# A change to a kernel

A Trainium2 kernel in Tile for eight cores. Each change is traced through the code before it is run; then its result is given, and at the end why.

## The inputs

From the reference program:

~~~python
D_MODEL = 2048
BATCH = 1
SEQ = 512
DEPTH = 1
POOL_WINDOWS = (2, 4, 8, 16)
POOL_GROUPS = 4
POOL_GROUP_DIM = D_MODEL // 16
POOL_WIDTH = POOL_GROUPS * POOL_GROUP_DIM
GDN_HEAD_DIM = 128
GDN_HEADS = (3 * D_MODEL // 8) // GDN_HEAD_DIM
GDN_WIDTH = GDN_HEADS * GDN_HEAD_DIM
GDN_CONV = 4
GDN_CHUNK = 64
LRU_BLOCK_DIM = 128
LRU_WIDTH = D_MODEL - POOL_WIDTH - GDN_WIDTH
LRU_BLOCKS = LRU_WIDTH // LRU_BLOCK_DIM
LRU_CONV = 4
LRU_C = 8.0
IN_SIZES = (POOL_WIDTH, GDN_WIDTH, GDN_WIDTH, GDN_WIDTH, GDN_WIDTH, GDN_HEADS, GDN_HEADS, LRU_WIDTH, LRU_WIDTH)
IN_COLS = POOL_WIDTH + 4 * GDN_WIDTH + 2 * GDN_HEADS + 2 * LRU_WIDTH
D_FF = 3 * D_MODEL
FFN_CONV = 3
EPS = 1e-6
kernel_name = 'hymba_pool_gdn_rglru_convffn'
~~~

The reference program's inputs, by name, type and shape, before any split over the cores:

~~~text
x: bfloat16 [1, 512, 2048]
norm1_w: bfloat16 [1, 2048]
w_in: bfloat16 [1, 2048, 5132]
pool_w: bfloat16 [1, 4, 128, 128]
pool_b: bfloat16 [1, 4, 128]
pool_scale: bfloat16 [1, 512]
gdn_conv_w: bfloat16 [1, 4, 2304]
gdn_a_log: bfloat16 [1, 6]
gdn_dt_bias: bfloat16 [1, 6]
gdn_norm_w: bfloat16 [1, 128]
lru_conv_w: bfloat16 [1, 4, 768]
lru_conv_b: bfloat16 [1, 768]
lru_wa: bfloat16 [1, 6, 128, 128]
lru_ba: bfloat16 [1, 768]
lru_wx: bfloat16 [1, 6, 128, 128]
lru_bx: bfloat16 [1, 768]
lru_lambda: bfloat16 [1, 768]
w_out: bfloat16 [1, 2048, 2048]
norm2_w: bfloat16 [1, 2048]
ffn_up: bfloat16 [1, 2048, 12288]
ffn_conv_w: bfloat16 [1, 3, 6144]
ffn_down: bfloat16 [1, 6144, 2048]
final_norm_w: bfloat16 [2048]
~~~

## The kernel

This version passes the check below. Parts that the changes do not touch are left out, as marked.

~~~python
import numpy as np
import ml_dtypes
from concourse import mybir
import concourse.bass as bass
from concourse.mybir import AluOpType as A, ActivationFunctionType as F
BF = mybir.dt.bfloat16
F32 = mybir.dt.float32
GROUPS = [list(range(8))]
ALL8 = ("core_a", "core_b", "hbm")
LEVELS = (1, 2, 4, 8, 16, 32, 64)
EPS = 1e-6
def input_shard_spec():
# ... lines 13 to 18 left out
def const_tables():
    p = np.arange(128)[:, None]
    q = np.arange(128)[None, :]
    ident = (p == q)
    cb1 = np.stack([ident, p <= q], 1).astype(ml_dtypes.bfloat16)
    masks = []
    for b in LEVELS:
        masks.append(((p // b) % 2 == 0) & (q // b == p // b + 1))
    for b in LEVELS[:-1]:
        masks.append(((q // b) % 2 == 0) & (p // b == q // b + 1))
    cb2 = np.stack(masks, 1).astype(ml_dtypes.bfloat16)
# ... lines 30 to 40 stand in the diff
        absel[h, h, 0] = 1
        absel[6 + h, h, 1] = 1
    band = np.zeros((8, 128, 3, 256))
    for c in range(8):
        w, base, t0 = (2, 4, 8, 16)[c % 4], 192 * (c // 4), 256 * (c // 4)
# ... lines 46 to 49 left out
    return dict(cb1=cb1, cb2=cb2, sel=sel.astype(ml_dtypes.bfloat16), m16=m16, absel=absel,
                band=band.astype(ml_dtypes.bfloat16))
def kernel(tc, ins, outs):
    nc = tc.nc
    out = outs[0][0]
    V, S, G, T = nc.vector, nc.scalar, nc.gpsimd, nc.tensor
    dma = nc.sync.dma_start
    tabs = {k: nc.inline_tensor(v, name="tab_" + k) for k, v in const_tables().items()}
    pid = nc.sync.partition_id()
    h6 = pid % 6
# ... lines 60 to 63 left out
    win = ins["w_in"][0].rearrange("(k p) f -> p k f", p=128)
    up = ins["ffn_up"][0].rearrange("(k p) f -> p k f", p=128)
# ... lines 66 to 69 left out
    ):
        cnt = [0]
        def bank(i, dtype=F32, shape=None):
            cnt[0] += 1
            if shape is None:
                shape = [128, 512] if dtype == F32 else [128, 1024]
            return pp.tile(shape, dtype, name="bk%d_%d" % (i, cnt[0]), tag="bank%d" % i)
        rot = [0]
        def mm(dtype=F32, shape=None):
            rot[0] = (rot[0] + 1) % 4
            return bank(rot[0], dtype, shape)
        kt = lambda shape, dtype, name: keep.tile(shape, dtype, name=name, tag=name)
        cb1 = kt([128, 2, 128], BF, "cb1")
        ident, trib = cb1[:, 0, :], cb1[:, 1, :]
        ones = kt([128, 128], BF, "ones")[:]
        onesf = kt([128, 128], F32, "onesf")[:]
        sel = kt([128, 4, 64], BF, "sel")
        m16 = kt([64, 64], F32, "m16")
        absel = kt([12, 2], F32, "absel")
# ... lines 89 to 94 left out
        PT = kt([128, 25], F32, "PT")
        y2_all = kt([128, 16, 512], BF, "y2_all")
        yl_all = y2_all[:, 0:8]
        yp_all = y2_all[:, 8:12].rearrange("p a f -> p (a f)").rearrange("p (r t) -> p r t", r=8)
        n2r = kt([2, 128], BF, "n2r")
        yg_all = kt([128, 8, 512], BF, "yg_all")
        x1_all = [kt([128, 8, 512], BF, "x1_all%d" % m) for m in range(2)]
        ss_all = kt([8, 512], F32, "ss_all")
        xr64 = kt([64, 8, 256], BF, "xr64")
        xo = kt([64, 8, 256], BF, "xo")
        wout = kt([128, 16, 256], BF, "wout")
        upw = [[kt([128, 16, 256], BF, "upw%d_%d" % (gv, i)) if i < 1 else None for i in range(3)] for gv in range(2)]
        x1T = kt([128, 2, 512], BF, "x1T")
        early_cm = tc.sbuf_pool(name="early", bufs=1, reuse_waits="tile")
        early = early_cm.__enter__()
# ... lines 110 to 117 stand in the diff
        wb = {n: et([128, 16, 128], BF, "w_" + n) for n in ("q", "k", "v", "xr")}
        cb2 = et([128, 13, 128], BF, "cb2")
        band = et([128, 3, 256], BF, "band")
        poolw = et([128, 128], BF, "poolw")
# ... lines 122 to 127 left out
        xin = ins["x"][0]
        for h in range(2):
            dma(out=xt[64 * h:64 * h + 64, :], in_=xin[:, 1024 * h:1024 * h + 1024])
        S.dma_start(out=cb1[:], in_=tabs["cb1"][:, :, :])
        S.dma_start(out=n1r[:], in_=ins["norm1_w"][0].rearrange("(k p) -> k p", p=128))
        S.preload_act_table_set("natural_log_exp_and_others")
        c0 = 128 * h6
        dma(out=wab[:], in_=win[:, :, 3584:3596])
        dma(out=wb["k"][:], in_=win[:, :, bass.ds(1280 + 128 * h6, 128)])
        dma(out=prmA[0:12, :], in_=ins["gdn_conv_w"][0].rearrange("t (j h c) -> t j h c", j=3, c=128)[:, :, bass.ds(h6, 1), :].rearrange("t j a c -> (t j a) c"))
        dma(out=prmA[12:16, :], in_=ins["lru_conv_w"][0][:, bass.ds(c0, 128)])
        dma(out=absel[:], in_=tabs["absel"][:, bass.ds(h6, 1), :].rearrange("p a b -> p (a b)"))
        dma(out=alog[:, 0:1], in_=ins["gdn_a_log"][0:1, bass.ds(h6, 1)].partition_broadcast(128).rearrange("p a b -> p (a b)"))
        dma(out=alog[:, 1:2], in_=ins["gdn_dt_bias"][0:1, bass.ds(h6, 1)].partition_broadcast(128).rearrange("p a b -> p (a b)"))
        def load_up(gv, i, t):
            dma(out=t[:], in_=up[:, :, bass.ds(6144 * gv + 256 * i + 768 * pid, 256)])
        def load_w(name, src):
            wb[name] = et([128, 16, 128], BF, "w_" + name)
            dma(out=wb[name][:], in_=src)
        G.memset(onesf, 1.0)
        G.memset(ones, 1.0)
# ... lines 149 to 151 left out
        V.memset(eps_t[:, 2:3], float(np.log(0.5)))
        V.memset(eps_t[:, 3:4], float(np.log(128.0 ** -0.5)))
        eps1, one1, lnhalf, lnq, eps4 = (eps_t[:, i:i + 1] for i in range(5))
        cc_cm = tc.collective(
            replica_groups=GROUPS,
            shared_outs=[hT[0][:], hT[1][:], rs[:], ab_all[:], xo[:], yl_all, yp_all, yg_all[:], x1_all[0][:], x1_all[1][:], ss_all[:]],
# ... lines 158 to 160 left out
        def bcast(dst, src, **kw):
            s = next(sems)
            inc = cc.remote_dma_broadcast_einops(dst, src, remote_sem=s, **kw)
            cc.wait_inc(s, inc, acquire=[dst])
# ... lines 165 to 170 left out
        S.activation(sq[:], xt[:], F.Square, accum_out=ssx[:])
        V.tensor_tensor(fold[:], ident[:, 0:64], ident[:, 64:128], A.add)
        pst = [bank(6, BF), bank(4, BF)]
        pn = bank(5, BF)
        for b in range(8):
            T.transpose(pst[b // 4][:, 128 * (b % 4):128 * (b % 4) + 128], xt[:, 128 * b:128 * b + 128], ident)
            if b == 3:
                T.transpose(pn[:, 0:16], n1r[:], ident[0:16, 0:16])
# ... lines 179 to 183 left out
        for i in range(2):
            bcast(hT[i][:], hTm[i][:].rearrange("p b h r -> p (b h) r"), repeat="R p k f -> S p R k f")
        V.tensor_scalar(fss[:], fold[:], ssx[:], None, A.mult)
        pss0 = bank(5)
        T.matmul(pss0[:, 0:64], lhsT=onesf, rhs=fss[:], start=True, stop=True)
        S.activation(lrs[:], pss0[:, 0:64], F.Ln, scale=1.0 / 2048, bias=eps1)
        S.activation(rso[:], lrs[:], F.Exp, scale=-0.5)
        bcast(rs[:], rso[:], repeat="R p f -> S p R f")
        psab = bank(7)
        for k in range(16):
            T.matmul(psab[0:12, 0:64], lhsT=wab[:, k, :], rhs=hTm[(k % 8) // 4][:, k % 4, k // 8, :], start=(k == 0), stop=(k == 15))
        abm = et([12, 64], F32, "abm")
# ... lines 196 to 215 stand in the diff
        dg = et([128, 16, 128], BF, "dg")
        for j in (1, 0, 2):
            for t in range(4):
                V.tensor_scalar(dg[:, 4 * j + t, :], ident, PA[:, 3 * t + j:3 * t + j + 1], None, A.mult)
        for t in range(4):
            V.tensor_scalar(dg[:, 12 + t, :], ident, PA[:, 12 + t:13 + t], None, A.mult)
        col = lambda i: PT[:, i:i + 1]
        raw = {}
        for n in ("k", "q", "v", "xr"):
            raw[n] = et([128, 515], BF, "raw_" + n)
            G.memset(raw[n][:, 0:3], 0.0)
        pj = {}
        korder = [k for i in range(2) for k in range(16) if (k % 8) // 4 == i]
        def proj_part(n, a, b):
            if a == 0:
                pj[n] = mm()
            for i in range(a, b):
                k = korder[i]
                T.matmul(pj[n][:], lhsT=wb[n][:, k, :], rhs=hT[(k % 8) // 4][:, :, (k % 4) * 2 + k // 8, :], start=(i == 0), stop=(i == 15))
        def evac_raw(n):
            V.tensor_tensor(raw[n][:, 3:515], pj[n][:], rsf, A.mult)
        pcv_ = {}
        def conv4(name, j):
            p = mm()
            for t in range(4):
# ... lines 241 to 253 stand in the diff
            dma(out=wout[:], in_=ins["w_out"][0].rearrange("(k p) f -> p k f", p=128))
            dma(out=n2r[:], in_=ins["norm2_w"][0].rearrange("(k p) -> k p", p=128)[bass.ds(2 * pid, 2), :])
            dma(out=sel[:], in_=tabs["sel"][:, :, :])
# ... lines 257 to 281 stand in the diff
            for i in range(a, b):
                k = korder[i]
                T.matmul(pj["pool"][:, 0:320], lhsT=wb["pool"][:, k, :], rhs=hT[(k % 8) // 4][:, bass.ds(3 * thalf, 5), (k % 4) * 2 + k // 8, :],
                         start=(i == 0), stop=(i == 15))
# ... lines 286 to 293 stand in the diff
                units[ui[0]]()
                ui[0] += 1
        proj_part("k", 0, 12)
        gs = et([128, 20, 4], F32, "gs")
        gb = et([128, 3, 4], BF, "gb")
        gcol = lambda i: gs[:, i, :]
# ... lines 300 to 309 stand in the diff
        V.tensor_copy(al[:, 0:2], alog[:])
        S.activation(al[:, 2:3], al[:, 0:1], F.Exp)
        V.tensor_scalar(al[:, 3:4], al[:, 2:3], -1.0, None, A.mult)
        V.tensor_scalar(gcol(XA), pabv[:, :, 0], al[:, 1:2], None, A.add)
        V.tensor_scalar(gcol(NB), pabv[:, :, 1], -1.0, 80.0, A.mult, A.min)
        V.tensor_scalar(gcol(XN), gcol(XA), -1.0, None, A.mult)
        V.tensor_tensor(gcol(AB), gcol(XA), gcol(XN), A.max)
        S.activation(gcol(E1), gcol(AB), F.Exp, scale=-1.0)
        S.activation(gcol(EB), gcol(NB), F.Exp)
        S.activation(gcol(L1), gcol(E1), F.Ln, bias=one1)
        S.preload_act_table_set("silu_and_others")
        V.scalar_tensor_tensor(gcol(SPL), gcol(XA), 0.0, gcol(L1), A.max, A.add)
        V.tensor_scalar(gcol(GG), gcol(SPL), al[:, 3:4], None, A.mult)
        V.tensor_copy(gb[:, 0, :], gcol(GG))
        V.tensor_copy(gcol(GH), gb[:, 0, :])
        V.tensor_tensor(gb[:, 1, :], gcol(GG), gcol(GH), A.subtract)
# ... lines 326 to 333 stand in the diff
        for i in range(2):
            T.matmul(pg[:, 4:8], lhsT=ones, rhs=gb[:, i, :], start=(i == 0), stop=(i == 1))
        pgr = bank(6)
        for n in range(4):
            for i in range(2):
                T.matmul(pgr[:, 128 * n:128 * n + 128], lhsT=gb[:, i, n:n + 1].to_broadcast([128, 128]), rhs=trib, start=(i == 0), stop=(i == 1))
        pbr = bank(7)
# ... lines 341 to 346 stand in the diff
        def l2norm_a(n, src, bk):
            sqt = et([128, 512], BF, "sqt_" + n)
            V.tensor_tensor(sqt[:], src[:], src[:], A.mult)
            pss = bank(bk) if bk is not None else mm()
            T.matmul(pss[:], lhsT=ones, rhs=sqt[:], start=True, stop=True)
            return pss
        def l2norm_b(n, src, pss, eps, b=None):
            lnt = et([128, 512], F32, "lnt_" + n)
            S.activation(lnt[:], pss[:], F.Ln, bias=eps)
            rk = et([128, 512], BF, "rk_" + n)
            if b is None:
                S.activation(rk[:], lnt[:], F.Exp, scale=-0.5)
            else:
                S.activation(rk[:], lnt[:], F.Exp, scale=-0.5, bias=b)
# ... lines 361 to 367 stand in the diff
        for n in range(4):
            V.tensor_scalar(dla[:, n, :], pgr[:, 128 * n:128 * n + 128], gs[:, GC, n:n + 1], 0.0, A.subtract, A.max)
        for n in range(4):
            V.tensor_scalar(dua[:, n, :], pgr[:, 128 * n:128 * n + 128], gs[:, GC, n:n + 1], 0.0, A.subtract, A.min)
        DU = et([128, 4, 128], BF, "DU")
        DL = et([128, 4, 128], BF, "DL")
        DUb = et([128, 4, 128], BF, "DUb")
        DLb = et([128, 4, 128], BF, "DLb")
        DUi = et([128, 4, 128], BF, "DUi")
        eGr = et([128, 512], BF, "eGr")
# ... lines 378 to 396 stand in the diff
            LB[b] = et([128, 4, 128], BF, "LB%d" % b)
        U = et([128, 4, 128], BF, "U")
        L = et([128, 4, 128], BF, "L")
# ... lines 400 to 419 stand in the diff
        pkt = bank(7, BF)
        for n in range(4):
            c = slice(128 * n, 128 * n + 128)
            T.transpose(pkt[:, c], kT[:, c], ident)
        V.tensor_tensor(gcol(KDS), gcol(GL), gcol(GC), A.subtract)
        S.activation(gcol(EG), gcol(GC), F.Exp)
        S.activation(gcol(KDS), gcol(KDS), F.Exp)
        S.activation(gcol(EGL), gcol(GL), F.Exp)
        ktok = et([128, 4, 128], BF, "ktok")
        S.activation(ktok[:], pkt[:, 0:512].rearrange("p (n t) -> p n t", n=4), F.Copy)
        V.tensor_tensor(gcol(KBS), gcol(BE), gcol(EG), A.mult)
        V.tensor_scalar(gcol(VBS), gcol(BE), 0.5, None, A.mult)
        kv = et([128, 4, 256], BF, "kv")
        kd = et([128, 4, 128], BF, "kd")
        egI = et([128, 4, 128], BF, "egI")
        pb3 = lambda i: gs[:, i, :].unsqueeze(2).to_broadcast([128, 4, 128])
        def inv_level(b, f1, f2, act=()):
            last = b == 64
            rows = R[:].rearrange("p n (j two b) -> p n j two b", two=2, b=b)
            rowst = Rt[:].rearrange("p n (j two b) -> p n j two b", two=2, b=b)
            py = bank(4, F32)
            pyv = py[:, 0:256].rearrange("p (n j b) -> p n j b", n=4, b=b)
            for n in range(4):
                T.matmul(pyv[:, n], lhsT=LB[b][:, n, :], rhs=rows[:, n, :, 1, :], start=True, stop=True)
            y = et([128, 4, 64], BF, "y%d" % (LEVELS.index(b) % 2))
            S.activation(y[:].rearrange("p n f -> p (n f)"), py[:, 0:256], F.Copy)
            if not last:
                pz = bank(5, F32)
                pzv = pz[:, 0:256].rearrange("p (n j b) -> p n j b", n=4, b=b)
                for n in range(4):
                    T.matmul(pzv[:, n], lhsT=UB[b][:, n, :], rhs=rowst[:, n, :, 0, :], start=True, stop=True)
                z = et([128, 4, 64], BF, "z%d" % (LEVELS.index(b) % 2))
                V.tensor_copy(z[:].rearrange("p n f -> p (n f)"), pz[:, 0:256])
            fill(f1)
            p1 = bank(6, F32)
            for n in range(4):
                T.matmul(p1[:, 64 * n:64 * n + 64], lhsT=Rt[:, n, :], rhs=y[:, n, :], start=True, stop=True)
            if not last:
                p2 = bank(7, F32)
                for n in range(4):
                    T.matmul(p2[:, 64 * n:64 * n + 64], lhsT=R[:, n, :], rhs=z[:, n, :], start=True, stop=True)
            V.tensor_tensor(rows[:, :, :, 1, :], rows[:, :, :, 1, :],
                            p1[:, 0:256].rearrange("p (n j b) -> p n j b", n=4, b=b), A.subtract)
            if not last:
                V.tensor_tensor(rowst[:, :, :, 0, :], rowst[:, :, :, 0, :],
# ... lines 465 to 480 stand in the diff
        hb = et([128, 4], F32, "hb")
# ... lines 482 to 490 stand in the diff
        nth = et([128, 512], F32, "nth")
        S.activation(tr[:], pg2["r"][:], F.Tanh, scale=0.5, bias=hb[:, 0:1])
# ... lines 493 to 504 stand in the diff
        pvt = mm(BF)
        for n in range(4):
# ... lines 507 to 524 stand in the diff
            T.matmul(pw[n // 2][:, 256 * (n % 2):256 * (n % 2) + 256], lhsT=R[:, n, :], rhs=kv[:, n, :], start=True, stop=True)
        S.activation(wcu[:, 0:2, :], pw[0][:].rearrange("p (n t) -> p n t", n=2), F.Copy)
# ... lines 527 to 538 stand in the diff
            T.matmul(pA[:, 128 * n - 128:128 * n], lhsT=wc(n), rhs=kd[:, n, :], start=True, stop=True)
        V.tensor_tensor(AT[:], egI[:, 1:3, :], pA[:, 0:256].rearrange("p (n t) -> p n t", n=2), A.subtract)
        st_ps = [bank(7), bank(4), bank(7)]
        SS = et([128, 3, 128], BF, "SS")
        def state(n):
            T.matmul(st_ps[n][:, 0:128], lhsT=kd[:, n, :], rhs=uc(n), start=True, stop=(n == 0))
            if n:
# ... lines 546 to 596 stand in the diff
        V.tensor_scalar(zz[:], zz[:], col(0), None, A.mult)
        og = et([128, 512], BF, "ogt")
        V.tensor_tensor(og[:], po[:], zz[:], A.mult)
# ... lines 600 to 607 stand in the diff
        def out_lru(m):
            mc = slice(128 * m, 128 * m + 128)
            for j in range(6):
                T.matmul(po1[m][:], lhsT=wout[:, 10 + j, mc], rhs=yl_all[:, j, :], start=False, stop=False)
        def out_res(m):
            mc = slice(128 * m, 128 * m + 128)
            for r in range(8):
                T.matmul(po1[m][:, 64 * r:64 * r + 64], lhsT=xo[:, r, mc], rhs=ident[0:64, 0:64], start=(r == 0), stop=False)
# ... lines 616 to 620 left out
        pu = mm(BF)
        for n in range(3):
            w = 128 if n < 2 else 64
            T.transpose(pu[0:w, 128 * n:128 * n + 128], uT[:, 128 * n:128 * n + w], ident)
        u = et([128, 3, 128], BF, "u")
        V.tensor_copy(u[:, 0:2], pu[:, 0:256].rearrange("p (n c) -> p n c", n=2))
        V.tensor_copy(u[0:64, 2], pu[0:64, 256:384])
        out_res(1)
        pd = mm()
        for n in range(3):
# ... lines 631 to 642 stand in the diff
        x1q = et([128, 2, 512], BF, "x1q")
        n2col = et([128, 2], F32, "n2col")
        pn2 = bank(5, BF)
        T.transpose(pn2[:, 0:2], n2r[:], ident[0:2, 0:2])
        V.tensor_copy(n2col[:], pn2[:, 0:2])
        out_more(0, lambda j: yg_all[:, j, :], 4, 6, False)
        out_more(1, lambda j: yg_all[:, j, :], 4, 6, False)
        for m in range(2):
            out_more(m, lambda j: yp_all.rearrange("p (h g) t -> p g h t", h=2)[:, j], 0, 4, True)
            S.activation(x1s[m][:], po1[m][:], F.Copy, scale=n2col[:, m:m + 1])
            bcast(x1_all[m][:], x1s[m][:], repeat="R p f -> S p R f")
            V.tensor_copy(x1T[:, m, :], po1[m][:])
            V.tensor_tensor(x1q[:, m, :], x1T[:, m, :], x1T[:, m, :], A.mult)
        pq = bank(4)
        for m in range(2):
            T.matmul(pq[0:1, :], lhsT=ones[:, 0:1], rhs=x1q[:, m, :], start=(m == 0), stop=(m == 1))
        ssr = et([1, 512], F32, "ssr")
        V.tensor_copy(ssr[:], pq[0:1, :])
        bcast(ss_all[:], ssr[:], repeat="R p f -> S (R p) f")
# ... lines 662 to 665 left out
        lt = lambda shape, dtype, name: late.tile(shape, dtype, name=name, tag=name)
        down = lt([128, 6, 2048], BF, "down")
        for gv in range(2):
            for i in (1, 2):
                upw[gv][i] = lt([128, 16, 256], BF, "upw%d_%d" % (gv, i))
        y2f = y2_all[:].rearrange("p a f -> p (a f)")
        e3 = [y2f[:, 2048 * i:2048 * i + 2048] for i in range(4)]
        e4 = [lt([64, 8, 512], BF, "e4_%d" % i) for i in range(4)]
        fnw = lt([64, 512], BF, "fnw")
        V.tensor_copy(upw[0][1][0:1, 0, 0:1], x1T[0:1, 1, 0:1])
        for i in (1, 2):
# ... lines 677 to 697 stand in the diff
            for r in range(8):
                T.matmul(pf[f, gv][:], lhsT=upw[gv][f // 2][:, 2 * r + m, 128 * (f % 2):128 * (f % 2) + 128], rhs=x1_all[m][:, r, :],
                         start=(m == 0 and r == 0), stop=(m == 1 and r == 7))
        for f in range(6):
            for gv in range(2):
# ... lines 703 to 708 stand in the diff
        for f in range(6):
            pgv = [pf[f, 0], pf[f, 1]]
            gp = lt([128, 514], BF, "gp%d" % (f % 2))
            V.memset(gp[:, 0:2], 0.0)
            V.tensor_tensor(gp[:, 2:514], pgv[0][:], r2[:], A.mult)
            w3 = lambda t: col(7 + 6 * t + f)
            cv = lt([128, 512], BF, "cv%d" % (f % 2))
            V.tensor_scalar(cv[:], gp[:, 2:514], w3(2), None, A.mult)
# ... lines 717 to 729 stand in the diff
                if j == 0:
                    parts[t] = lt([128, 2048], BF, "part%d" % (t % 2))
                part = parts[t]
                p = bank(j)
# ... lines 734 to 736 left out
                if j % 2:
                    S.activation(part[:, 512 * j:512 * j + 512], p[:], F.Copy)
                else:
                    V.tensor_copy(part[:, 512 * j:512 * j + 512], p[:])
            def send(t):
                part = parts[t]
                own = part[:, bass.ds(vpid * 256, 256)]
                V.tensor_tensor(own, own, x1r[:, t, :], A.add)
                s = next(sems)
                inc = cc.remote_dma_broadcast_einops(e3[t], part[:], remote_sem=s, rearrange="R (S i) f -> S (R i) f")
                cc.wait_inc(s, inc, acquire=[e3[t]])
            def final_a(t):
                pf = fins[t] = bank(4 + 2 * (t % 2))
                for j in range(4):
                    T.matmul(pf[0:64, :], lhsT=sel[:, j, :], rhs=e3[t][:, 512 * j:512 * j + 512], start=(j == 0), stop=(j == 3))
                fs = lt([64, 4], F32, "fs%d" % t)
                fsq = lt([64, 512], BF, "fsq%d" % (t % 2))
                S.activation(fsq[:], pf[0:64, :], F.Square, accum_out=fs[:, 0:1])
                fins[t] = (pf, fs)
            def final_b(t):
                pf, fs = fins[t]
                pf2 = bank(5 + 2 * (t % 2))
                T.matmul(pf2[0:64, 0:1], lhsT=m16[:], rhs=fs[:, 0:1], start=True, stop=True)
                S.activation(fs[:, 1:2], pf2[0:64, 0:1], F.Ln, scale=1.0 / 2048, bias=eps_t[0:64, 0:1])
                S.activation(fs[:, 2:3], fs[:, 1:2], F.Exp, scale=-0.5)
                fo = lt([64, 512], BF, "fo%d" % t)
                V.scalar_tensor_tensor(fo[:], pf[0:64, :], fs[:, 2:3], fnw[:], A.mult, A.mult)
# ... lines 764 to 779 stand in the diff
~~~

## The check

Each version is built for the chip and then run in the instruction-level simulator with its race detector on. The run must end, and the outputs must be finite and agree with the reference within bounds. A version can fail by a data race, a semaphore race, a deadlock, NaN or inf, wrong values, a read of memory that it has not written, or a refusal by the build. The simulator fills memory that was never written with NaN and refuses most reads of bytes that still belong to an earlier tile. Tile gives a tile its slot at its first write; tiles of one tag take their slots in the order in which the code first writes them, while other ready work may be reordered; a deadlock over slots is found when the kernel is built.

## Change 1, to the kernel above

~~~diff
--- before.py
+++ after.py
@@ -30,11 +30,11 @@
     sel = np.zeros((128, 4, 64))
     for j in range(4):
         for k in range(128):
-            sel[k, j, 16 * j + k % 16] = 1
+            sel[k, j, 4 * (k % 16) + j] = 1
     m16 = np.zeros((128, 64), np.float32)
     for a in range(64):
         for b in range(64):
-            if a % 16 == b % 16:
+            if a // 4 == b // 4:
                 m16[a, b] = 1
     absel = np.zeros((12, 6, 2), np.float32)
     for h in range(6):
@@ -110,8 +110,9 @@
         shared = {"xt": "P0", "dua": "P0", "la": "P0", "ssr": "P0", "dla": "P1", "lnt_q": "P1",
                   "m2": "P1", "sq": "P2", "tr": "P2", "nth": "P3", "wab": "P3",
                   "lnm": "P4", "lno": "P4", "lnt_k": "P4", "bi": "P5", "x1q": "P5", "zl": "P5", "yp": "tq",
-                  "w_k": "W0", "w_gr": "W0", "w_q": "W1", "w_z": "W1", "w_xr": "W2", "w_pool": "W2",
-                  "sqt_q": "sqt_k", "rk_q": "rk_k", "uT": "s_k", "u": "sqt_k", "dT": "tv", "osq": "tz", "og": "zc_", "hh": "ti"}
+                  "w_k": "W0", "w_gr": "W0", "w_xr": "W1", "w_z": "W1", "w_q": "W2", "w_pool": "W2",
+                  "sqt_q": "sqt_k", "rk_q": "rk_k", "uT": "s_k", "u": "sqt_k", "dT": "tv", "osq": "LB8", "hh": "ti",
+                  "ro": "UB2", "gz": "UB4", "ogt": "UB8", "x1s0": "LB1", "x1s1": "LB2", "ggr": "UB16", "mh": "LB4"}
         et = lambda shape, dtype, name: early.tile(shape, dtype, name=name, tag=shared.get(name, name))
         xt = et([128, 1024], BF, "xt")
         wab = et([128, 16, 12], BF, "wab")
@@ -196,20 +197,19 @@
         V.tensor_tensor(abm[:], psab[0:12, 0:64], rso[0:12, :], A.mult)
         bcast(ab_all[:], abm[:], repeat="R p f -> S p R f")
         rsf = rs[:].rearrange("p r f -> p (r f)")
-        V.tensor_copy(wb["q"][0:1, 0, 0:1], abm[0:1, 0:1])
+        V.tensor_copy(wb["xr"][0:1, 0, 0:1], abm[0:1, 0:1])
+        dma(out=wb["xr"][:], in_=win[:, :, bass.ds(3596 + 128 * h6, 128)])
         dma(out=wb["q"][:], in_=win[:, :, bass.ds(512 + 128 * h6, 128)])
-        dma(out=cb2[:], in_=tabs["cb2"][:, :, :])
-        dma(out=wb["xr"][:], in_=win[:, :, bass.ds(3596 + 128 * h6, 128)])
         for r, nm in ((1, "lru_conv_b"), (2, "lru_ba"), (3, "lru_bx"), (4, "lru_lambda")):
             dma(out=prmB[r:r + 1, :], in_=ins[nm][0:1, bass.ds(c0, 128)])
         dma(out=prmB[0:1, :], in_=ins["gdn_norm_w"][0:1, :])
-        dma(out=wb["v"][:], in_=win[:, :, bass.ds(2048 + 128 * h6, 128)])
         dma(out=prmB[5:6, :], in_=ins["pool_b"][0][bass.ds(p4, 1), :])
         dma(out=prmB[6:7, :], in_=ins["pool_scale"][0:1, bass.ds(128 * p4, 128)])
         dma(out=prmB[7:25, :], in_=ins["ffn_conv_w"][0].rearrange("t (m c) -> (t m) c", c=128))
+        dma(out=cb2[:], in_=tabs["cb2"][:, :, :])
+        dma(out=wb["v"][:], in_=win[:, :, bass.ds(2048 + 128 * h6, 128)])
         dma(out=wawx[:, 0, :], in_=ins["lru_wa"][0][bass.ds(h6, 1)].rearrange("a p c -> (a p) c"))
         dma(out=wawx[:, 1, :], in_=ins["lru_wx"][0][bass.ds(h6, 1)].rearrange("a p c -> (a p) c"))
-        dma(out=xr64[:], in_=xin.rearrange("r (s f) -> r s f", s=8))
         pprm = bank(5, BF)
         T.transpose(pprm[:, 0:16], prmA[:], ident[0:16, 0:16])
         V.tensor_copy(PA[:], pprm[:, 0:16])
@@ -241,13 +241,12 @@
                 T.matmul(p[:], lhsT=dg[:, 4 * j + t, :], rhs=raw[name][:, t:t + 512], start=(t == 0), stop=(t == 3))
             pcv_[name] = p
         units = []
-        def add_proj(n, done):
-            for a in range(0, 16, 4):
-                units.append(lambda a=a: (proj_part(n, a, a + 4), done() if a == 12 else None))
-        add_proj("q", lambda: (evac_raw("q"), load_w("z", win[:, :, bass.ds(2816 + 128 * h6, 128)])))
-        units.append(lambda: conv4("q", 0))
         def xr_done():
             evac_raw("xr")
+            load_w("z", win[:, :, bass.ds(2816 + 128 * h6, 128)])
+            dma(out=xr64[:], in_=xin.rearrange("r (s f) -> r s f", s=8))
+        def q_done():
+            evac_raw("q")
             load_w("pool", win[:, :, bass.ds(128 * p4, 128)])
             dma(out=band[:], in_=tabs["band"][bass.ds(pid, 1)].rearrange("a p b c -> (a p) b c"))
             dma(out=poolw[:], in_=ins["pool_w"][0][bass.ds(p4, 1)].rearrange("a p c -> (a p) c"))
@@ -257,25 +256,27 @@
             dma(out=m16[:], in_=tabs["m16"][0:64, :])
             for gv in range(2):
                 load_up(gv, 0, upw[gv][0])
-        add_proj("xr", xr_done)
-        units.append(lambda: conv4("xr", 3))
         xc = et([128, 512], BF, "xc")
+        gr = et([128, 512], BF, "gr")
+        gw = et([128, 512], F32, "gw")
+        zz = et([128, 512], BF, "zz")
+        zc_ = et([128, 512], F32, "zc_")
+        uT = et([128, 320], BF, "uT")
         pg2 = {}
         def gates():
             for i, n in enumerate(("r", "i")):
                 pg2[n] = mm()
                 T.matmul(pg2[n][:], lhsT=wawx[:, i, :], rhs=xc[:], start=True, stop=True)
-        add_proj("v", lambda: evac_raw("v"))
-        units.append(lambda: conv4("v", 2))
-        gr = et([128, 512], BF, "gr")
-        zz = et([128, 512], BF, "zz")
-        zc_ = et([128, 512], F32, "zc_")
+        def gr_done():
+            V.tensor_tensor(gr[:], pj["gr"][:], rsf, A.mult)
+            c = 2.0 * float(np.sqrt(2.0 / np.pi))
+            G.tensor_tensor(gw[:], gr[:], gr[:], A.mult)
+            G.tensor_scalar(gw[:], gw[:], -0.044715 * c, -c, A.mult, A.add)
+            G.tensor_tensor(gw[:], gw[:], gr[:], A.mult)
+            G.tensor_scalar(gw[:], gw[:], 80.0, None, A.min)
         def z_done():
             V.tensor_tensor(zz[:], pj["z"][:], rsf, A.mult)
             V.tensor_scalar(zc_[:], zz[:], -1.0, 80.0, A.mult, A.min)
-        add_proj("gr", lambda: V.tensor_tensor(gr[:], pj["gr"][:], rsf, A.mult))
-        add_proj("z", z_done)
-        uT = et([128, 320], BF, "uT")
         def pool_part(a, b):
             if a == 0:
                 pj["pool"] = mm()
@@ -286,8 +287,12 @@
             if b == 16:
                 V.tensor_tensor(uT[:].rearrange("p (r f) -> p r f", r=5), pj["pool"][:, 0:320].rearrange("p (r f) -> p r f", r=5),
                                 rs[:, bass.ds(3 * vhalf, 5), :], A.mult)
-        for a in range(0, 16, 4):
-            units.append(lambda a=a: pool_part(a, a + 4))
+        U4 = lambda n, i, done=None: lambda: (proj_part(n, 4 * i, 4 * i + 4), done() if i == 3 else None)
+        units += [U4("xr", 0), U4("xr", 1), U4("xr", 2), U4("xr", 3, xr_done), U4("q", 0), lambda: conv4("xr", 3)]
+        units += [U4("q", 1), U4("q", 2), U4("q", 3, q_done), U4("v", 0), lambda: conv4("q", 0), U4("v", 1), U4("v", 2)]
+        units += [U4("v", 3, lambda: evac_raw("v")), U4("gr", 0), lambda: conv4("v", 2), U4("gr", 1), U4("gr", 2), U4("gr", 3, gr_done)]
+        units += [U4("z", 0), U4("z", 1), U4("z", 2), U4("z", 3, z_done)]
+        units += [lambda a=a: pool_part(a, a + 4) for a in range(0, 16, 4)]
         ui = [0]
         def fill(n):
             for _ in range(n):
@@ -300,10 +305,10 @@
         pab = bank(4)
         abf = ab_all[:].rearrange("p r f -> p (r f)")
         pabv = pab[:, 0:8].rearrange("p (n c) -> p n c", c=2)
+        for n in range(4):
+            T.matmul(pabv[:, n, :], lhsT=abf[:, 128 * n:128 * n + 128], rhs=absel[:], start=True, stop=True)
         proj_part("k", 12, 16)
         evac_raw("k")
-        for n in range(4):
-            T.matmul(pabv[:, n, :], lhsT=abf[:, 128 * n:128 * n + 128], rhs=absel[:], start=True, stop=True)
         load_w("gr", win[:, :, bass.ds(4364 + 128 * h6, 128)])
         al = et([128, 4], F32, "al")
         XA, XN, AB, E1, L1, SPL, GG, GC, GL, NB, EB, BE, EG, KBS, KDS, EGL, VBS, GH = range(18)
@@ -326,8 +331,6 @@
         V.tensor_scalar(gcol(EB), gcol(EB), 1.0, None, A.add)
         V.reciprocal(gcol(BE), gcol(EB))
         V.tensor_copy(gb[:, 2, :], gcol(BE))
-        conv4("k", 1)
-        fill(2)
         pg = bank(5)
         for i in range(2):
             T.matmul(pg[:, 0:4], lhsT=trib, rhs=gb[:, i, :], start=(i == 0), stop=(i == 1))
@@ -341,6 +344,8 @@
         for n in range(4):
             T.matmul(pbr[:, 128 * n:128 * n + 128], lhsT=gb[:, 2, n:n + 1].to_broadcast([128, 128]), rhs=ident, start=True, stop=True)
         V.tensor_copy(gs[:, GC:GC + 2, :], pg[:, 0:8].rearrange("p (a b) -> p a b", a=2))
+        conv4("k", 1)
+        fill(1)
         sk = et([128, 512], BF, "s_k")
         S.activation(sk[:], pcv_["k"][:], F.Silu)
         S.preload_act_table_set("natural_log_exp_and_others")
@@ -361,7 +366,6 @@
             o = et([128, 512], BF, "n_" + n)
             V.tensor_tensor(o[:], src[:], rk[:], A.mult)
             return o
-        fill(1)
         pssk = l2norm_a("k", sk, 4)
         dua = et([128, 4, 128], F32, "dua")
         dla = et([128, 4, 128], F32, "dla")
@@ -378,19 +382,18 @@
         bc4 = lambda m: m.unsqueeze(1).to_broadcast([128, 4, 128])
         kT = l2norm_b("k", sk, pssk, eps1)
         S.activation(DL[:], dla[:], F.Exp, scale=-1.0)
-        S.activation(DU[:], dua[:], F.Exp)
+        fill(2)
         for n in range(4):
             V.tensor_scalar(DLb[:, n, :], DL[:, n, :], gs[:, BE, n:n + 1], None, A.mult)
-        V.tensor_tensor(DUb[:], DU[:], pbr[:].rearrange("p (n t) -> p n t", n=4), A.mult)
-        G.tensor_tensor(DUi[:], DU[:], bc4(trib), A.mult)
-        fill(2)
-        S.activation(eGr[:], pgr[:], F.Exp)
         pkk = bank(5)
         for n in range(4):
             c = slice(128 * n, 128 * n + 128)
             T.matmul(pkk[:, c], lhsT=kT[:, c], rhs=kT[:, c], start=True, stop=True)
         kkb = et([128, 4, 128], BF, "kkb")
         S.activation(kkb[:], pkk[:].rearrange("p (n t) -> p n t", n=4), F.Copy)
+        S.activation(DU[:], dua[:], F.Exp)
+        V.tensor_tensor(DUb[:], DU[:], pbr[:].rearrange("p (n t) -> p n t", n=4), A.mult)
+        S.activation(eGr[:], pgr[:], F.Exp)
         UB, LB = {}, {}
         for b in LEVELS[:-1]:
             UB[b] = et([128, 4, 128], BF, "UB%d" % b)
@@ -400,20 +403,25 @@
         R = et([128, 4, 128], BF, "R")
         Rt = et([128, 4, 128], BF, "Rt")
         LB[64] = L
-        def blocks(e, b):
-            i = LEVELS.index(b)
-            e.tensor_tensor(LB[b][:], L[:], bc4(cb2[:, 7 + i, :]), A.mult)
-            e.tensor_tensor(UB[b][:], U[:], bc4(cb2[:, i, :]), A.mult)
+        def lblock(e, b):
+            e.tensor_tensor(LB[b][:], L[:], bc4(cb2[:, 7 + LEVELS.index(b), :]), A.mult)
+        def ublock(e, b):
+            e.tensor_tensor(UB[b][:], U[:], bc4(cb2[:, LEVELS.index(b), :]), A.mult)
         V.tensor_tensor(L[:], kkb[:], DLb[:], A.mult)
         V.tensor_tensor(U[:], kkb[:], DUb[:], A.mult)
-        blocks(V, 1)
+        ublock(V, 1)
         V.tensor_tensor(R[:], bc4(ident), UB[1][:], A.subtract)
+        lblock(V, 2)
+        lblock(V, 1)
         V.tensor_tensor(Rt[:], bc4(ident), LB[1][:], A.subtract)
-        blocks(V, 2)
-        blocks(G, 4)
-        blocks(G, 8)
-        blocks(V, 16)
-        blocks(V, 32)
+        ublock(V, 2)
+        for b in (4, 8):
+            lblock(G, b)
+            ublock(G, b)
+        G.tensor_tensor(DUi[:], DU[:], bc4(trib), A.mult)
+        for b in (16, 32):
+            lblock(V, b)
+            ublock(V, b)
         V.memset(L[0:64, :, :], 0.0)
         V.memset(L[64:128, :, 64:128], 0.0)
         fill(2)
@@ -465,16 +473,7 @@
                                 p2[:, 0:256].rearrange("p (n j b) -> p n j b", n=4, b=b), A.subtract)
             fill(f2)
         tq, q2, tv, v2 = (et([128, 512], BF, n) for n in ("tq", "q2", "tv", "v2"))
-        fill(1)
-        inv_level(2, 1, 1)
-        S.preload_act_table_set("gelu_apprx_tanh_and_others")
-        S.activation(tq[:], pcv_["q"][:], F.Tanh, scale=0.5)
-        V.scalar_tensor_tensor(q2[:], tq[:], 1.0, pcv_["q"][:], A.add, A.mult)
-        G.tensor_tensor(kv[:, :, 0:128], ktok[:], pb3(KBS), A.mult)
-        G.tensor_tensor(kd[:], ktok[:], pb3(KDS), A.mult)
-        for n in range(1, 3):
-            G.tensor_scalar(egI[:, n, :], ident, gs[:, EGL, n:n + 1], None, A.mult)
-        pprm2 = mm(BF)
+        pprm2 = bank(4, BF)
         T.transpose(pprm2[:, 0:25], prmB[:], ident[0:25, 0:25])
         V.tensor_copy(PT[:], pprm2[:, 0:25])
         lp = et([128, 8], F32, "lp")
@@ -482,9 +481,20 @@
         V.tensor_scalar(lp[:, 0:1], col(4), -1.0, None, A.mult)
         V.tensor_tensor(lp[:, 1:2], lp[:, 0:1], col(4), A.max)
         V.tensor_scalar(hb[:, 0:2], PT[:, 2:4], 0.5, None, A.mult)
+        S.activation(lp[:, 2:3], lp[:, 1:2], F.Exp, scale=-1.0)
+        S.activation(lp[:, 3:4], lp[:, 2:3], F.Ln, bias=one1)
+        V.scalar_tensor_tensor(lp[:, 4:5], lp[:, 0:1], 0.0, lp[:, 3:4], A.max, A.add)
+        V.tensor_scalar(lp[:, 5:6], lp[:, 4:5], -4.0, None, A.mult)
+        V.tensor_scalar(lp[:, 6:7], lp[:, 4:5], 4.0, None, A.mult)
+        fill(1)
+        inv_level(2, 1, 1)
+        S.preload_act_table_set("gelu_apprx_tanh_and_others")
+        S.activation(xc[:], pcv_["xr"][:], F.Identity, bias=col(1))
+        G.tensor_tensor(kv[:, :, 0:128], ktok[:], pb3(KBS), A.mult)
+        G.tensor_tensor(kd[:], ktok[:], pb3(KDS), A.mult)
+        for n in range(1, 3):
+            G.tensor_scalar(egI[:, n, :], ident, gs[:, EGL, n:n + 1], None, A.mult)
         inv_level(4, 1, 1)
-        S.activation(xc[:], pcv_["xr"][:], F.Identity, bias=col(1))
-        inv_level(8, 1, 1)
         gates()
         tr = et([128, 512], F32, "tr")
         ti = et([128, 512], BF, "ti")
@@ -493,12 +503,22 @@
         S.activation(ti[:], pg2["i"][:], F.Tanh, scale=0.5, bias=hb[:, 1:2])
         ixc = et([128, 512], BF, "ixc")
         V.scalar_tensor_tensor(ixc[:], ti[:], 1.0, xc[:], A.add, A.mult)
-        inv_level(16, 1, 1)
+        inv_level(8, 2, 1)
+        S.activation(nth[:], tr[:], F.Tanh, scale=lp[:, 6:7], bias=lp[:, 6:7])
+        S.activation(tq[:], pcv_["q"][:], F.Tanh, scale=0.5)
+        V.scalar_tensor_tensor(q2[:], tq[:], 1.0, pcv_["q"][:], A.add, A.mult)
+        inv_level(16, 2, 1)
         S.activation(tv[:], pcv_["v"][:], F.Tanh, scale=0.5)
         V.scalar_tensor_tensor(v2[:], tv[:], 1.0, pcv_["v"][:], A.add, A.mult)
         S.preload_act_table_set("natural_log_exp_and_others")
+        la = et([128, 512], F32, "la")
         pssq = l2norm_a("q", q2, None)
-        inv_level(32, 1, 1)
+        inv_level(32, 2, 1)
+        S.activation(la[:], tr[:], F.Exp, scale=lp[:, 5:6], bias=lp[:, 5:6])
+        m2 = et([128, 512], F32, "m2")
+        V.tensor_tensor(m2[:], la[:], la[:], A.mult)
+        V.scalar_tensor_tensor(m2[:], m2[:], 1.0, nth[:], A.add, A.mult)
+        V.tensor_scalar(m2[:], m2[:], 1e-18, None, A.max)
         qT = l2norm_b("q", q2, pssq, eps4, lnq)
         qd = et([128, 512], BF, "qd")
         G.tensor_tensor(qd[:], qT[:], eGr[:], A.mult)
@@ -507,18 +527,16 @@
             c = slice(128 * n, 128 * n + 128)
             T.transpose(pvt[:, c], v2[:, c], ident)
         V.tensor_tensor(kv[:, :, 128:256], pvt[:, 0:512].rearrange("p (n t) -> p n t", n=4), pb3(VBS), A.mult)
-        S.activation(lp[:, 2:3], lp[:, 1:2], F.Exp, scale=-1.0)
-        S.activation(lp[:, 3:4], lp[:, 2:3], F.Ln, bias=one1)
-        V.scalar_tensor_tensor(lp[:, 4:5], lp[:, 0:1], 0.0, lp[:, 3:4], A.max, A.add)
-        V.tensor_scalar(lp[:, 5:6], lp[:, 4:5], -4.0, None, A.mult)
-        V.tensor_scalar(lp[:, 6:7], lp[:, 4:5], 4.0, None, A.mult)
-        inv_level(64, 1, 1)
+        inv_level(64, 2, 2)
         pat = mm()
         for n in range(4):
             c = slice(128 * n, 128 * n + 128)
             T.matmul(pat[:, c], lhsT=kT[:, c], rhs=qT[:, c], start=True, stop=True)
         att = et([128, 4, 128], BF, "att")
         V.tensor_tensor(att[:], pat[:].rearrange("p (n t) -> p n t", n=4), DUi[:], A.mult)
+        mh = et([128, 512], BF, "mh")
+        lnm = et([128, 512], F32, "lnm")
+        S.activation(lnm[:], m2[:], F.Ln)
         pw = [bank(4), bank(5)]
         wcu = et([128, 4, 256], BF, "wcu")
         for n in range(4):
@@ -527,12 +545,10 @@
         V.tensor_copy(wcu[:, 2:4, :], pw[1][:].rearrange("p (n t) -> p n t", n=2))
         wc = lambda n: wcu[:, n, 0:128]
         uc = lambda n: wcu[:, n, 128:256]
-        la = et([128, 512], F32, "la")
-        S.activation(la[:], tr[:], F.Exp, scale=lp[:, 5:6], bias=lp[:, 5:6])
-        S.preload_act_table_set("gelu_apprx_tanh_and_others")
-        S.activation(nth[:], tr[:], F.Tanh, scale=lp[:, 6:7], bias=lp[:, 6:7])
-        ggr = et([128, 512], BF, "ggr")
-        fill(1)
+        S.activation(mh[:], lnm[:], F.Exp, scale=0.5, bias=lnhalf)
+        V.memset(mh[:, 0:1], 0.5)
+        bi = et([128, 512], F32, "bi")
+        G.tensor_tensor(bi[:], mh[:], ixc[:], A.mult)
         pA = bank(6)
         AT = et([128, 2, 128], BF, "AT")
         for n in (1, 2):
@@ -546,51 +562,42 @@
                 T.matmul(st_ps[n][:, 0:128], lhsT=AT[:, n - 1, :], rhs=SS[:, n - 1, :], start=False, stop=True)
             S.activation(SS[:, n, :], st_ps[n][:, 0:128], F.Copy)
         state(0)
-        S.activation(ggr[:], gr[:], F.Gelu_apprx_tanh)
         pQ = bank(5)
         for n in range(1, 4):
             T.matmul(pQ[:, 128 * n - 128:128 * n], lhsT=wc(n), rhs=att[:, n, :], start=True, stop=True)
         Qe = et([128, 3, 128], BF, "Qe")
         V.tensor_tensor(Qe[:], qd[:, 128:512].rearrange("p (n t) -> p n t", n=3), pQ[:, 0:384].rearrange("p (n t) -> p n t", n=3), A.subtract)
+        S.activation(gw[:], gw[:], F.Exp)
+        state(1)
         fill(1)
-        state(1)
-        S.preload_act_table_set("natural_log_exp_and_others")
-        fill(1)
+        S.activation(gw[:], gw[:], F.Ln, bias=one1)
         state(2)
-        m2 = et([128, 512], F32, "m2")
-        V.tensor_tensor(m2[:], la[:], la[:], A.mult)
-        V.scalar_tensor_tensor(m2[:], m2[:], 1.0, nth[:], A.add, A.mult)
-        V.tensor_scalar(m2[:], m2[:], 1e-18, None, A.max)
-        fill(1)
+        ggr = et([128, 512], BF, "ggr")
+        S.activation(ggr[:], gw[:], F.Exp, scale=-1.0)
         po = bank(6)
         for n in range(4):
             c = slice(128 * n, 128 * n + 128)
             T.matmul(po[:, c], lhsT=uc(n), rhs=att[:, n, :], start=True, stop=(n == 0))
             if n:
                 T.matmul(po[:, c], lhsT=SS[:, n - 1, :], rhs=Qe[:, n - 1, :], start=False, stop=True)
-        mh = et([128, 512], BF, "mh")
-        lnm = et([128, 512], F32, "lnm")
-        S.activation(lnm[:], m2[:], F.Ln)
-        S.activation(mh[:], lnm[:], F.Exp, scale=0.5, bias=lnhalf)
-        V.memset(mh[:, 0:1], 0.5)
         osq = et([128, 512], BF, "osq")
         S.activation(osq[:], po[:], F.Square)
-        bi = et([128, 512], F32, "bi")
-        G.tensor_tensor(bi[:], mh[:], ixc[:], A.mult)
-        hh = et([128, 512], BF, "hh")
-        V.tensor_tensor_scan(hh[:], la[:], bi[:], 0.0, A.mult, A.add)
-        yl = et([128, 512], BF, "yl")
-        V.tensor_tensor(yl[:], hh[:], ggr[:], A.mult)
-        bcast(xo[:], xr64[:], rearrange="R p S f -> S p R f")
         fill(1)
         pon = bank(5)
         T.matmul(pon[:], lhsT=ones, rhs=osq[:], start=True, stop=True)
+        hh = et([128, 512], BF, "hh")
+        V.tensor_tensor_scan(hh[:], la[:], bi[:], 0.0, A.mult, A.add)
+        V.tensor_tensor(gr[:], gr[:], ggr[:], A.mult)
+        yl = et([128, 512], BF, "yl")
+        V.tensor_tensor(yl[:], hh[:], gr[:], A.mult)
+        bcast(xo[:], xr64[:], rearrange="R p S f -> S p R f")
+        bcast(yl_all, yl[:], repeat="R p f -> S p R f")
         ze = et([128, 512], F32, "zl")
         gz = et([128, 512], BF, "gz")
+        lno = et([128, 512], F32, "lno")
+        ro = et([128, 512], BF, "ro")
         S.activation(zc_[:], zc_[:], F.Exp)
         S.activation(ze[:], zc_[:], F.Ln, bias=one1)
-        lno = et([128, 512], F32, "lno")
-        ro = et([128, 512], BF, "ro")
         S.activation(lno[:], pon[:], F.Ln, scale=1.0 / 128, bias=eps1)
         S.activation(ro[:], lno[:], F.Exp, scale=-0.5)
         S.activation(gz[:], ze[:], F.Exp, scale=-1.0)
@@ -600,8 +607,6 @@
         V.tensor_tensor(og[:], og[:], ro[:], A.mult)
         yg = et([128, 512], BF, "yg")
         V.tensor_tensor(yg[:], og[:], gz[:], A.mult)
-        bcast(yl_all, yl[:], repeat="R p f -> S p R f")
-        bcast(yg_all[:], yg[:], repeat="R p f -> S p R f")
         fill(2)
         assert ui[0] == len(units), (ui[0], len(units))
         po1 = [bank(6), bank(7)]
@@ -631,12 +636,13 @@
             w = 128 if n < 2 else 64
             T.matmul(pd[:, 0:256], lhsT=u[0:w, n, :], rhs=band[0:w, n, :], start=(n == 0), stop=(n == 2))
         dT = et([128, 256], BF, "dT")
-        S.activation(dT[:], pd[:, 0:256], F.Copy)
+        V.tensor_copy(dT[:], pd[:, 0:256])
         out_lru(0)
         py_ = mm()
         T.matmul(py_[:, 0:256], lhsT=poolw[:], rhs=dT[:], start=True, stop=True)
         yp = et([128, 256], BF, "yp")
         V.tensor_scalar(yp[:], py_[:, 0:256], col(5), col(6), A.add, A.mult)
+        bcast(yg_all[:], yg[:], repeat="R p f -> S p R f")
         bcast(yp_all, yp[:], repeat="R p f -> S p R f")
         out_lru(1)
         x1s = [et([128, 512], BF, "x1s%d" % m) for m in range(2)]
@@ -677,21 +683,8 @@
             for gv in range(2):
                 load_up(gv, i, upw[gv][i])
         dma(out=down[:], in_=ins["ffn_down"][0].rearrange("(k p) f -> p k f", p=128))
-        for j in range(4):
-            dma(out=fnw[16 * j:16 * j + 16, :], in_=ins["final_norm_w"][512 * j:512 * j + 512].partition_broadcast(16))
-        pr2 = bank(7)
-        T.matmul(pr2[:], lhsT=onesf[0:8, :], rhs=ss_all[:], start=True, stop=True)
-        lr2 = lt([128, 512], F32, "lr2")
-        r2 = lt([128, 512], BF, "r2")
-        S.activation(lr2[:], pr2[:], F.Ln, scale=1.0 / 2048, bias=eps1)
-        S.activation(r2[:], lr2[:], F.Exp, scale=-0.5)
-        x1r = lt([128, 4, 256], BF, "x1r")
-        px = bank(5, BF)
-        for i in range(4):
-            for m in range(2):
-                T.transpose(px[:, 256 * i + 128 * m:256 * i + 128 * m + 128], x1T[:, m, 128 * i:128 * i + 128], ident)
-        V.tensor_copy(x1r[:].rearrange("p i c -> p (i c)"), px[:])
-        S.preload_act_table_set("gelu_apprx_tanh_and_others")
+        for i in range(16):
+            dma(out=fnw[4 * i:4 * i + 4, :], in_=ins["final_norm_w"].rearrange("(j f) -> j f", j=4))
         act = [lt([128, 512], BF, "act%d" % f) for f in range(6)]
         pf = {}
         def up_mm(f, gv, m):
@@ -703,6 +696,19 @@
                 pf[f, gv] = bank(4 * ((f // 2) % 2) + 2 * (f % 2) + gv)
             if f == 0:
                 continue
+            if f == 2:
+                pr2 = bank(6)
+                T.matmul(pr2[:], lhsT=onesf[0:8, :], rhs=ss_all[:], start=True, stop=True)
+                lr2 = lt([128, 512], F32, "lr2")
+                r2 = lt([128, 512], BF, "r2")
+                S.activation(lr2[:], pr2[:], F.Ln, scale=1.0 / 2048, bias=eps1)
+                S.activation(r2[:], lr2[:], F.Exp, scale=-0.5)
+                x1r = lt([128, 4, 256], BF, "x1r")
+                px = bank(7, BF)
+                for i in range(4):
+                    for m in range(2):
+                        T.transpose(px[:, 256 * i + 128 * m:256 * i + 128 * m + 128], x1T[:, m, 128 * i:128 * i + 128], ident)
+                V.tensor_copy(x1r[:].rearrange("p i c -> p (i c)"), px[:])
             todo = [(0, g, v, m) for m in range(2) for g in range(2) for v in range(2)] if f == 1 else [(f, f, v, m) for v in range(2) for m in range(2)]
             for _, g, v, m in todo:
                 up_mm(g, v, m)
@@ -717,13 +723,15 @@
             V.scalar_tensor_tensor(cv[:], gp[:, 1:513], w3(1), cv[:], A.mult, A.add)
             V.scalar_tensor_tensor(cv[:], gp[:, 0:512], w3(0), cv[:], A.mult, A.add)
             gl = lt([128, 512], BF, "gl%d" % (f % 2))
+            if f == 0:
+                S.preload_act_table_set("gelu_apprx_tanh_and_others")
             S.activation(gl[:], cv[:], F.Gelu_apprx_tanh)
             vv = lt([128, 512], BF, "vv%d" % (f % 2))
             V.tensor_tensor(vv[:], pgv[1][:], r2[:], A.mult)
             V.tensor_tensor(act[f][:], vv[:], gl[:], A.mult)
         with tc.collective(replica_groups=GROUPS, shared_outs=e3 + [t[:] for t in e4], sems=8) as cc:
             sems = iter(cc.sems)
-            outv = out.rearrange("(t R i) (j f) -> t j i R f", t=4, R=8, j=4)
+            outv = out.rearrange("(t R i) (j f) -> t (i j) R f", t=4, R=8, j=4)
             S.preload_act_table_set("natural_log_exp_and_others")
             parts, fins = {}, {}
             def down_mm(t, j):
@@ -764,16 +772,15 @@
                 s = next(sems)
                 inc = cc.remote_dma_broadcast_einops(e4[t][:], fo[:], remote_sem=s, repeat="R p f -> S p R f")
                 cc.wait_inc(s, inc, acquire=[e4[t][:]])
-                for j in range(4):
-                    dma(out=outv[t, j], in_=e4[t][16 * j:16 * j + 16, :, :])
+                dma(out=outv[t], in_=e4[t][:])
             for t in range(4):
                 for j in range(4):
                     down_mm(t, j)
                     if t and j == 2:
                         final_a(t - 1)
-                    if t and j == 3:
-                        final_b(t - 1)
                 send(t)
+                if t:
+                    final_b(t - 1)
             final_a(3)
             final_b(3)
         late_cm.__exit__(None, None, None)
~~~

### Trace

1. Hunks in order.
   - `sel`/`m16`: rows permuted to p = 4i+j.
   - `shared`: W1 and W2 swap owners. `osq`, `ro`, `gz`, `ogt`, `x1s0`, `x1s1`, `ggr` and `mh` move onto UB/LB tags.
   - Weight DMAs: reordered, and the xr64 load moves.
   - `units`: rewritten, with new `gw` on GpSimd.
   - pab matmuls, `conv4("k")` and DU/DUb/eGr/DUi move; `blocks` is split in two.
   - `pprm2` moves to bank 4 and `lp` is computed earlier. xc, gates, nth, la and m2 move up.
   - The gelu becomes exp/ln/exp.
   - Broadcasts are reordered, and `dT` goes to V.
   - `fnw` fill changes; pr2/px move into f==2 on banks 6 and 7.
   - `outv` is merged, and final_b follows send.

2. Output permutation. `sel[k, j, 4 * (k % 16) + j]` makes pf row 4i+j equal the sum over k%16==i of slice j.
   - `m16` with `a // 4 == b // 4` sums the four j rows of token i.
   - `fnw[4 * i:4 * i + 4, :]` takes the weight as (j f)->j f, so row 4i+j holds slice j.
   - In `outv`, i has stride 2048 and j stride 512 with count 4. Since 4*512 = 2048, (i j) merges to stride 512, count 64; `outv[t]` is [64, 8, 512], the shape of `e4[t]`. All four agree.

3. Unit count. xr, q, v, gr, z and pool give 24, plus three convs: 27.
   - Fills: 1+2+2+1 = 6. Levels 2 and 4 add 2 each (10); 8, 16 and 32 add 3 each (19); 64 adds 4 (23). Then 1+1+2 gives 27, so the assert holds.
   - Trips: xr0; xr1, xr2; xr3, q0; conv xr; level 2: q1, q2; level 4: q3, v0; level 8: conv q, v1, v2; level 16: v3, gr0, conv v; level 32: gr1 to gr3; level 64: z0 to z3; then pool.
   - Each consumer follows its producer: xc after conv xr, tq after conv q, tv after conv v, and ggr after gr3.

4. mm rotation. Does a bank get a new tile before its old reader in the code? The order is k→1, conv k→2, xr→3, q→0, conv xr→1, v→2, r→3, i→0, conv q→1, gr→2, conv v→3, pssq→0, pvt→1, z→2, pat→3, pool→0, pu→1, pd→2, py_→3.
   - Bank 1: xc is read before conv q, and q2 before pvt.
   - Bank 2: `evac_raw("v")` in v3 precedes gr0, and gr_done precedes z0.
   - Bank 3: tr precedes conv v; v2 precedes pat.
   - Bank 0: ti precedes pssq; lnt_q precedes pool.
   - No reversed pair appears.

5. W tags. W1 holds w_xr then w_z, loaded in xr_done after the last xr matmul. W2 holds w_q then w_pool, loaded in q_done. W0 is unchanged: gr is loaded after `proj_part("k", 12, 16)`. The tensor_copy into `wb["xr"][0:1, 0, 0:1]` is overwritten by the DMA, which Tile orders.

6. New shared tags; each tile is 1024 B per partition on both sides.
   - mh/LB4: LB4 is last read in level 4. ggr/UB16: level 16. osq/LB8 and ogt/UB8: level 8. ro/UB2 and x1s1/LB2: level 2. gz/UB4: level 4.
   - x1s0/LB1: LB1 is read only for Rt.
   - All the newcomers are written after level 64. Space: gw adds 2048 B, while eight 1024 B tags vanish.

7. Tag P1 holds dla, m2 and lnt_q, and the order of the last two is now reversed. `V.tensor_tensor(m2[:], la[:], la[:], A.mult)` comes before `l2norm_b("q", ...)`, yet `S.activation(lnm[:], m2[:], F.Ln)` is only after level 64. Does lnt_q wait for a reader that waits for lnt_q?
   - lnt_q's write is on ScalarE and needs m2 released. The release needs lnm, also on ScalarE but later in the code.
   - lnm's inputs: m2, which needs la, nth and tr; and slot P4, last held by lnt_k, released at rk_k long before. None depends on qT, pat, att or level 64.
   - So lnm is ready work and may be placed ahead of the slotless lnt_q. There is no cycle in the dependences; only an engine kept in strict code order would block. Both use the same exp/ln table set, with no preload between them.

8. Other P tags.
   - P0: xt, dua, la, ssr. dua's reader, DU, precedes la.
   - P2: tr follows sq. P3: nth follows wab. P4: lnt_k, lnm, lno.
   - P5: bi, zl, x1q. The scan reads bi before ze is written.
   - `hh` on ti: ixc has read ti.
   - sqt_k, sqt_q and u keep their order.

9. Banks 4 to 7 early.
   - pprm2 on bank 4 follows pssk, read by lnt_k, and precedes py.
   - DUb still reads pbr before pkt takes bank 7. eGr reads pgr before p1 takes bank 6. pkk follows pg, copied into gs.
   - `PT`, `hb` and `lp` are written before xc, gates, nth and la read them. The PSUM read of pprm2 is by V, which is legal.

10. gelu values. c = 2√(2/π), and gw = min(g(-0.044715c g² - c), 80). Exp, Ln(1+), then Exp(-) gives sigmoid(c(g+0.044715g³)), equal to 0.5(1+tanh). The clamp bounds exp near 5.5e34, finite in fp32; a very negative gw gives 1. `gr` times `ggr` is the gelu. The GpSimd operands are SBUF tiles; the Trainium skill's PSUM page bars GpSimd only from PSUM.

11. Block masks. lblock and ublock read L and U before `V.memset(L[0:64...])`; GpSimd's reads for 4 and 8 are tracked accesses, so the memset waits. UB1 is written before R, LB1 before Rt. DUi on GpSimd precedes att.

12. Broadcasts. The number of `next(sems)` calls is unchanged, and all cores run one code order. yl_all is acquired before out_lru; yg_all moves later but stays ahead of the printed out_more(…, 4, 6) reads. Lines 616 to 620 are left out. xr64 is loaded in xr_done, well before `bcast(xo[:], ...)`.

13. f==2 block. pf uses banks 0 to 3 for f=0,1 and 4,5 for f=2. pr2 takes 6 and px 7, after po1; f=3 then takes 6 and 7 after lr2 and the x1r copy. px's last column is 768+128+128 = 1024, which fits. r2 exists before the second loop. f=4 on banks 0,1 waits for VectorE reads of f=0 that come later in the code, but those need only r2 and pf[0], so they can proceed.

14. Tail. final_a(t-1) uses banks 4/6, final_b 5/7, down_mm 0 to 3. Moving final_b after send(t) keeps four sends plus four finals on 8 semaphores, each taken once.

15. Forecast: a pass. The riskiest access is lnt_q taking P1 behind m2; `S.activation(lnm[:], m2[:], F.Ln)` closes it, since it depends on nothing from lnt_q. Were that hoist not made, the build would report a deadlock.

Verdict before the run: it passes the check (chance of passing: 77 in 100).

### Result

The version deadlocked.

~~~text
concourse.bass_interp.DeadlockException: Deadlock detected!
Tile lnt_q_730 (needed by I-731, InstActivation from kernel.py::360) is waiting for a slot of tag 'P1' of pool 'early' (bufs=1); all of that tag's slots are held by m2_726.
If the tiles on a line above must be live at the same time, raise bufs= for their tag or give some of them another tag.
Core 0, ins I-733, InstActivation from kernel.py::365 deadlocked waiting for instruction I-731, InstActivation from kernel.py::360 to complete in instruction I-733
Core 0, ins I-735, InstTensorTensor from kernel.py::367 deadlocked waiting for instruction I-733, InstActivation from kernel.py::365 to complete in instruction I-735
Core 0, ins I-737, InstTensorTensor from kernel.py::524 deadlocked waiting for instruction I-735, InstTensorTensor from kernel.py::367 to complete in instruction I-737
Core 0, ins I-750, InstActivation from kernel.py::453 deadlocked waiting for instruction I-733, InstActivation from kernel.py::365 to start in instruction I-750
Core 0, ins I-761, InstMatmult from kernel.py::464 deadlocked waiting for instruction I-750, InstActivation from kernel.py::453 to complete in instruction I-761
Core 0, ins I-762, InstMatmult from kernel.py::464 deadlocked waiting for instruction I-750, InstActivation from kernel.py::453 to complete in instruction I-762
Core 0, ins I-762, InstMatmult from kernel.py::464 deadlocked waiting for instruction I-761, InstMatmult from kernel.py::464 to start in instruction I-762
Core 0, ins I-763, InstMatmult from kernel.py::464 deadlocked waiting for instruction I-761, InstMatmult from kernel.py::464 to start in instruction I-763
Core 0, ins I-763, InstMatmult from kernel.py::464 deadlocked waiting for instruction I-762, InstM
~~~

## Trying a fix

The first line has `lnt_q_730`, written by I-731 at line 360, waiting for the only slot of tag `P1`, held by `m2_726`. The change moved the writes of `m2` ahead of `l2norm_b("q", ...)` but left its last reader, `S.activation(lnm[:], m2[:], F.Ln)`, after `inv_level(64, 2, 2)`. Step 7 relied on hoisting that reader. The message shows ScalarE order instead: I-750, the `y` copy at 453, waits for I-733 to start, and I-733 waits for I-731. `lnm` stands behind both, so the slot is never freed. The list is cut after I-763. `lnt_q` needs a slot whose readers all precede it. `P2` gives one: `nth` and `la`, the readers of `tr`, come earlier on ScalarE, and no later tile takes `P2`. The other printed shared tags keep readers ahead of successors.

~~~diff
--- before.py
+++ after.py
@@ -108,5 +108,5 @@
         early_cm = tc.sbuf_pool(name="early", bufs=1, reuse_waits="tile")
         early = early_cm.__enter__()
-        shared = {"xt": "P0", "dua": "P0", "la": "P0", "ssr": "P0", "dla": "P1", "lnt_q": "P1",
+        shared = {"xt": "P0", "dua": "P0", "la": "P0", "ssr": "P0", "dla": "P1", "lnt_q": "P2",
                   "m2": "P1", "sq": "P2", "tr": "P2", "nth": "P3", "wab": "P3",
                   "lnm": "P4", "lno": "P4", "lnt_k": "P4", "bi": "P5", "x1q": "P5", "zl": "P5", "yp": "tq",
~~~

With `lnt_q` on `P2`, I-731 waits only for the reads of `tr` by `nth` and `la`, both earlier in ScalarE's code order, and `m2` may keep `P1` until `lnm`. `tr` and `lnt_q` both take 2048 bytes per partition, so the space total stays. The shared tag orders recounted show no second reversed pair. What remains is a value, build or race fault in the left-out lines or the merged output view that the deadlock hid. Chance of passing: 83 in 100.

The patched version stopped with an error in the simulator.

~~~text
concourse.bass_interp.WorkerFailure: Worker process crashed during simulation: 1 (exit code 1), 2 (exit code 1), 3 (exit code 1), 4 (exit code 1), 5 (exit code 1), 6 (exit code 1), 7 (exit code 1), 8 (exit code 1)
Worker 1 raised AssertionError: Valid range for Ln on the Scalar Engine is [-1.8446744073709552e19, 1.8446744073709552e19], got 2.5741813e21
(The other workers' errors are in this exception's `raised`, and on stderr.)
~~~

### A second try, on top of the first

The run shows that the first fault is gone: the slot wait on `P1` no longer appears, and a second fault that it hid now shows. Worker 1 gave `Ln` an input of 2.5741813e21, above its limit of 1.8446744e19; the other errors are not printed. The change computes the gelu as exp, ln, exp. `gr_done` clamps `gw` at 80, `S.activation(gw[:], gw[:], F.Exp)` may then give 5.5e34, and `S.activation(gw[:], gw[:], F.Ln, bias=one1)` reads that plus one. Here `gw` was about 49.3, from a `gr` near -7.5, while the limit is reached at 44.36. Step 10 checked only that fp32 stays finite. The clamp must lie below 44.36; 40 gives 2.4e17. The line of `zc_`, clamped at 80 before the same pair, is mended too. `NB` feeds no `Ln`.

~~~diff
--- before.py
+++ after.py
@@ -274,8 +274,8 @@
             G.tensor_scalar(gw[:], gw[:], -0.044715 * c, -c, A.mult, A.add)
             G.tensor_tensor(gw[:], gw[:], gr[:], A.mult)
-            G.tensor_scalar(gw[:], gw[:], 80.0, None, A.min)
+            G.tensor_scalar(gw[:], gw[:], 40.0, None, A.min)
         def z_done():
             V.tensor_tensor(zz[:], pj["z"][:], rsf, A.mult)
-            V.tensor_scalar(zc_[:], zz[:], -1.0, 80.0, A.mult, A.min)
+            V.tensor_scalar(zc_[:], zz[:], -1.0, 40.0, A.mult, A.min)
         def pool_part(a, b):
             if a == 0:
~~~

After the clamp at 40, `Exp` gives at most 2.4e17, so both `Ln` inputs stay far below 1.8e19. Where the clamp binds, the factor is about 4e-18, so `gr` or `zz` times it is negligible and the outputs keep their bounds. No tile, bank or semaphore moves. The risk left is a fault later than this `Ln`: a race in the moved broadcasts, or wrong values in the permuted tail. Chance of passing: 86 in 100.

The patched version passed the check.

The passing run confirms both patches together; the patched version was not run on a chip. It cures both faults for the check and keeps the change's order and gelu path. It gives up `gw` and `zc_` values above 40. The `zc_` hunk was not tested alone and mends a line where no run showed a fault. One number of the second try is false: "from a `gr` near -7.5" gives about 42; 49.3 needs about -8.0.

## Why change 1 failed

On a tag with `bufs=1`, the last reader of the tile that holds the slot must not wait for the next tile's first write by any path, be it data, another slot or its place on an in-order engine. Here it is the place on ScalarE. The build's message gives the slot wait and puts I-750 behind I-733, which waits for I-731. It is cut before `lnm`; that `lnm` stands behind them is inferred from the code order, and moving `lnt_q` off `P1` removed the deadlock. Before the change, `l2norm_b("q", ...)` wrote and read its tile before `m2` was first written.

The second rule is the simulator's range for `Ln` on ScalarE: a clamp ahead of `Exp` and `Ln` has to keep the input of `Ln` inside that range, which is narrower than fp32. Before the change `gr` went through `F.Gelu_apprx_tanh`, with no `Ln` on its path. The message names no line. That the value came from `gw` is inferred: `zc_` had the same clamp and the same `Exp` and `Ln` in the kernel that passed.

On a chip. The build stops while the instructions are being ordered, so no program exists and nothing reaches a chip.

The trace in hindsight. Step 7 went wrong, and step 15 rested on it. It found the right pair and asked the right question, then closed it with "So lnm is ready work and may be placed ahead of the slotless lnt_q."

That took a general permission to reorder as one that holds on ScalarE here. The absence of a data path from `lnt_q` to `lnm` was checked, but their order on ScalarE was dismissed as "only an engine kept in strict code order would block". The kernel's `tc.manual_schedule`, in the left-out lines, keeps ScalarE in code order, so with `lnm` behind the write of `lnt_q`, `lnm` cannot overtake it.

Step 15 named the deadlock correctly as its alternative. Step 10 missed the second fault: it held the clamp at 80 against the range of fp32 and not against that of `Ln`, the next function to read the value. The unit recount in step 3, the bank rotation in step 4 and the last column in step 13 hold.

To carry over. When a change moves one tile's first write ahead of another's on a `bufs=1` tag, check whether the first tile's last reader still stands before the second tile's first write in the code. If it does not, show that it waits for that write by no path, neither through data nor through another slot nor through an in-order engine. If both of those instructions are on one engine that is kept in code order, as `tc.manual_schedule` keeps ScalarE here, reordering does not close the question. When a function is rebuilt from `Exp` and `Ln`, check each intermediate value against the input range of the function that reads it, not against fp32 alone.
